# A change to a kernel

A Trainium2 kernel in raw Bass. Each change is traced through the code before it is run; then its result is given, and at the end why.

## The inputs

From the reference program:

~~~python
D_MODEL = 1024
BATCH = 1
SEQ = 1024
DEPTH = 2
GRID_W = 64
CTX_LEN = 256
D_MIX = D_MODEL
HEAD_DIM = 64
A_WIDTH = D_MIX // 2
A_HEADS = A_WIDTH // HEAD_DIM
A_KV_HEADS = A_HEADS // 4
A_GROUP = A_HEADS // A_KV_HEADS
B_WIDTH = D_MIX // 4
B_GROUPS = B_WIDTH // HEAD_DIM
CHUNK = 128
C_WIDTH = D_MIX // 4
C_HEADS = C_WIDTH // HEAD_DIM
C_QK_DIM = HEAD_DIM // 2
D_FF = 256 * ((8 * D_MODEL // 3 + 255) // 256)
CONV_W = 3
Q_BLOCK = 128
ROPE_THETA = 10000.0
EPS = 1e-6
N_MOD = 6
IN_SIZES = (A_WIDTH, A_KV_HEADS * HEAD_DIM, A_KV_HEADS * HEAD_DIM,
            B_WIDTH, B_WIDTH,
            C_WIDTH, C_WIDTH, C_WIDTH)
IN_SPLITS = tuple(int(s) for s in np.cumsum(IN_SIZES)[:-1])
D_IN = int(sum(IN_SIZES))
kernel_name = "hybrid_headgroup_dit_block"
_drawn_inputs = setup_inputs
def setup_inputs(seed: int = 0) -> dict:
    key = jax.random.key(seed)
    ks = jax.random.split(key, 26)
    nrm = lambda k, shp: jax.random.normal(k, shp, jnp.float32)
    L, D = DEPTH, D_MODEL
    return {
        "x": nrm(ks[0], (BATCH, SEQ, D)),
        "c": nrm(ks[1], (BATCH, D)),
        "ctx": nrm(ks[2], (BATCH, CTX_LEN, D)),
        "c_ctx": nrm(ks[3], (D,)),
        "w_mod": nrm(ks[4], (L, D, N_MOD * D)) * (0.5 * D ** -0.5),
        "b_mod": nrm(ks[5], (L, N_MOD * D)) * 0.01,
        "g_pre_mix": 1.0 + 0.02 * nrm(ks[6], (L, D)),
        "g_post_mix": 1.0 + 0.02 * nrm(ks[7], (L, D)),
        "w_in": nrm(ks[8], (L, D, D_IN)) * D ** -0.5,
        "gq_a": 1.0 + 0.02 * nrm(ks[9], (L, HEAD_DIM)),
        "gk_a": 1.0 + 0.02 * nrm(ks[10], (L, HEAD_DIM)),
        "gv_b": 1.0 + 0.02 * nrm(ks[11], (L, B_WIDTH)),
        "w_s": nrm(ks[12], (L, B_GROUPS, CHUNK, CHUNK)) * CHUNK ** -0.5,
        "b_s": nrm(ks[13], (L, B_GROUPS, CHUNK)) * 0.02,
        "lam_q1": nrm(ks[14], (L, C_QK_DIM)) * 0.1,
        "lam_k1": nrm(ks[15], (L, C_QK_DIM)) * 0.1,
        "lam_q2": nrm(ks[16], (L, C_QK_DIM)) * 0.1,
        "lam_k2": nrm(ks[17], (L, C_QK_DIM)) * 0.1,
        "g_sub_c": 1.0 + 0.02 * nrm(ks[18], (L, HEAD_DIM)),
        "w_out": nrm(ks[19], (L, D_MIX, D)) * D_MIX ** -0.5,
        "g_pre_ffn": 1.0 + 0.02 * nrm(ks[20], (L, D)),
        "g_post_ffn": 1.0 + 0.02 * nrm(ks[21], (L, D)),
        "w_up": nrm(ks[22], (L, D, 2 * D_FF)) * D ** -0.5,
        "w_conv": nrm(ks[23], (L, CONV_W, 2 * D_FF)) * CONV_W ** -0.5,
        "b_conv": nrm(ks[24], (L, 2 * D_FF)) * 0.02,
        "w_down": nrm(ks[25], (L, D_FF, D)) * D_FF ** -0.5,
    }
def setup_inputs(seed=0):
    import zlib
    import numpy as np
    out = dict(_drawn_inputs(seed))
    spreads = {}
    factors = {'g_pre_mix': 6.336,
     'g_post_mix': 6.464,
     'gq_a': 8.0,
     'gk_a': 8.0,
     'gv_b': 8.0,
     'b_s': 8.0,
     'lam_q1': 8.0,
     'lam_k1': 6.3,
     'lam_q2': 5.409,
     'lam_k2': 3.505,
     'g_sub_c': 55.915,
     'g_pre_ffn': 5.271,
     'g_post_ffn': 7.007,
     'b_conv': 5.467}
    for name, (base, spread) in spreads.items():
        noise = np.random.default_rng([zlib.crc32(name.encode()), seed]).standard_normal(out[name].shape)
        drawn = base * np.exp(spread * noise) if base else spread * noise
        out[name] = __import__('jax').numpy.asarray(drawn.astype(out[name].dtype))
    for name, factor in factors.items():
        out[name] = (out[name] * factor).astype(out[name].dtype)
    return out
~~~

## The kernel

This version passes the check below. Parts that the changes do not touch are left out, as marked.

~~~python
from contextlib import ExitStack
import numpy as np
import concourse.bass as bass
from concourse import mybir
F32 = mybir.dt.float32
F32R = mybir.dt.float32r
ALU = mybir.AluOpType
ACT = mybir.ActivationFunctionType
AX = mybir.AxisListType.X
P = 128
DEPTH = 2
D = 1024
SEQ = 1024
# ... lines 14 to 18 left out
BW = 256
# ... lines 20 to 27 left out
KD = D // P
CT = CTX_LEN // P
NT = (CTX_LEN + SEQ) // P
NF = DFF // P
# ... lines 32 to 43 left out
V_TAP = V_GFFN + KD
# ... lines 45 to 61 left out
    for width, at in ((HD, 0), (CD, HD)):
# ... lines 63 to 71 left out
def skewed(e, n, stages, ahead):
    last = max(lag for lag, _ in stages)
    assert ahead % 2 == 0 and n % 2 == 0 and ahead >= last
    for s in range(ahead):
# ... lines 76 to 78 left out
    with e.Fori(0, (n - ahead) // 2) as i:
        for u in range(2):
            for lag, stage in stages:
                stage(i * 2 + (ahead + u - lag), (u - lag) % 2)
# ... lines 83 to 113 left out
        at, end = arena[0], arena[0] + arena[1]
# ... lines 115 to 123 left out
    def sem(self, name):
        self.sems.append(self.nc.alloc_semaphore(f"{self.name}_{name}"))
        return self.sems[-1]
# ... lines 127 to 152 left out
class NormTurn:
    def __init__(self, ph, c, which, hT_d, t0):
        self.c, self.which, self.hT_d, self.t0 = c, which, hT_d, t0
        self.xn = ph.sb("xn", [P, 2, D])
        self.ss, self.ms, self.rs = (ph.sb(f"nt_{n}", [P, 2]) for n in ("ss", "ms", "rs"))
# ... lines 158 to 166 left out
        self.stored = [ph.sem("hT_stored0"), ph.sem("hT_stored1")]
    def credits(self, e, engine):
# ... lines 169 to 173 left out
        if engine == "sync":
            e.sem_inc(self.stored[0], 16)
            e.sem_inc(self.stored[1], 16)
    def scalar_norm(self, e, r, u, x):
        e.wait_ge(self.turned, r * 2 + 2)
        e.activation(self.xn[:, u, :], x, ACT.Square, scale=D ** -0.5, accum_out=self.ss[:, u:u + 1]).then_inc(self.ss_done, 1)
        e.wait_ge(self.rs_done, r + 1)
        e.mul(self.xn[:, u, :], x, self.rs[:, u:u + 1]).then_inc(self.xn_done, 1)
    def pool_norm(self, e, r, u):
        e.wait_ge(self.ss_done, r + 1)
        e.tensor_tensor(self.ms[:, u:u + 1], self.ss[:, u:u + 1], self.c.eps[:, 0:1], ALU.add).then_inc(self.ms_done, 1)
        e.wait_ge(self.ms_done, r + 1)
        e.tensor_tensor(self.rs[:, u:u + 1], self.ms[:, u:u + 1], self.c.minus_half[:, 0:1], ALU.pow).then_inc(self.rs_done, 1)
# ... lines 187 to 201 left out
    def scalar_hi(self, e, r, u, q, used=None):
        e.wait_ge(self.mod_done, r * 8 + 16)
        e.wait_ge(self.stored[u], q * 16 + 16)
# ... lines 205 to 210 left out
    def sync_store(self, e, r, u):
        e.wait_ge(self.lo_done, r + 3)
        e.dma_start(self.hT_d[r + self.t0], self.hs[:, u].bitcast(F32)).then_inc(self.stored[u], 16)
    def sync_end(self, e, n):
        for u in range(2):
            e.wait_ge(self.stored[u], 16 + 16 * (n // 2))
class Consts:
    pass
class Setup:
    def __init__(self, ph, l, c, inp):
# ... lines 221 to 225 left out
        self.zeroed, self.loaded, self.turned, self.vec_done, self.scaled, self.lam_done, self.exp_done = (
            ph.sem(f"s_{m}") for m in ("zeroed", "loaded", "turned", "vec_done", "scaled", "lam_done", "exp_done"))
        self.pieces = []
        for at, src in ((V_GMIX, inp["g_pre_mix"][l].rearrange("(r f) -> r f", f=P)),
                        (V_GFFN, inp["g_pre_ffn"][l].rearrange("(r f) -> r f", f=P)),
                        (V_TAP, inp["w_conv"][l].rearrange("w (r f) -> (w r) f", f=P)),
                        (V_BCONV, inp["b_conv"][l].rearrange("(r f) -> r f", f=P)),
                        (V_BS, inp["b_s"][l])):
# ... lines 234 to 244 left out
        for at, n, src in self.pieces:
# ... lines 246 to 261 left out
    def vector_rows(self, e):
        c = self.c
        e.wait_ge(self.loaded, 16 * self.n_loads)
        e.tensor_scalar(c.gk[:, :], c.gk[:, :], HD ** 0.5, None, ALU.mult).then_inc(self.scaled, 1)
        e.tensor_scalar(c.gsub[:, :], c.gsub[:, :], (1.0 - LAM_INIT[self.l]) * HD ** 0.5, None, ALU.mult).then_inc(self.scaled, 1)
# ... lines 267 to 275 left out
    def vector_ws(self, e):
        e.wait_ge(self.exp_done, 1)
        e.tensor_tensor(self.lam_dif[:, :], self.lam_exp[:, 1:2], self.lam_exp[:, 0:1], ALU.subtract).then_inc(self.scaled, 1)
        e.wait_ge(self.scaled, 3)
        e.tensor_scalar(self.c.minus_lam[:, :], self.lam_dif[:, :], LAM_INIT[self.l], None, ALU.subtract).then_inc(self.scaled, 1)
        e.wait_ge(self.turned, 2)
        e.tensor_copy(self.c.wsT[:, :, :], self.turn[:, :, :]).then_inc(self.scaled, 1)
class Modulation:
    CW, GRP = 512, 4
    NG = N_MOD * D // (CW * GRP)
    USES = {0: (("shift", 0, 0), ("scale", 0, 2)), 1: (("gate", 2, 0), ("shift", 1, 2)), 2: (("scale", 1, 0), ("gate", 5, 2))}
    def __init__(self, ph, cs, inp, mod_d, groups, ring, accs, one_bank=False):
# ... lines 288 to 294 left out
        self.acc = ph.ps("m_acc", [P, accs, self.CW])
        self.turn = self.acc[:, 0, :].rearrange("p (b f) -> p b f", f=P) if one_bank else ph.ps("m_turn", [P, 4, P])[:, :, :]
        self.w_in = [ph.sem(f"m_w_in{i}") for i in range(ring)]
        self.w_used, self.rows_done, self.turned, self.ab_done = (ph.sem(f"m_{m}") for m in ("w_used", "rows_done", "turned", "ab_done"))
        self.stored = {gi: ph.sem(f"m_stored{gi}") for gi, (_, g) in enumerate(groups) if any(kind == "gate" for kind, _, _ in self.USES[g])}
# ... lines 300 to 315 left out
    def chunk(self, e, n):
        gi, k = n // KD, n % KD
        l, g = self.groups[gi]
        acc = self.acc[:, gi % self.accs, :]
        if k == 0:
# ... lines 321 to 327 left out
            for j in range(self.GRP):
                r = (l * self.NG + g) * self.GRP + j
                e.matmul(acc[32 * j:32 * j + 32, :], self.sel[0:24, r, :], self.bias[0:24, :], start=True, stop=False)
        e.wait_ge(self.w_in[n % self.ring], 16 * (n // self.ring + 1))
        for j in range(self.GRP):
            ins = e.matmul(acc[32 * j:32 * j + 32, :], self.cs[0].act[:, k, :], self.wm[:, n % self.ring, j, :],
                           start=False, stop=(k == KD - 1))
        ins.then_inc(self.w_used, 1)
    def rows_out(self, e, gi):
        e.wait_ge(self.w_used, KD * (gi + 1))
        if gi >= 2:
            e.wait_ge(self.turned, gi - 1)
            if gi - 2 in self.stored:
                e.wait_ge(self.stored[gi - 2], 64)
        e.tensor_copy(self.rows[:, gi % 2, :], self.acc[:, gi % self.accs, :]).then_inc(self.rows_done, 1)
# ... lines 343 to 349 left out
    def to_ab(self, e, gi):
# ... lines 351 to 354 left out
        for kind, which, j in self.USES[g]:
            if kind == "gate":
                continue
            for v in range(2):
                src, dst = cols[:, j:j + 2, :, v], c.ab[:, v, which, 0 if kind == "scale" else 1, :].rearrange("p (j b) -> p j b", b=4)
                if kind == "scale":
# ... lines 361 to 364 left out
    def store(self, e, gi):
        l, g = self.groups[gi]
        for kind, m, j0 in self.USES[g]:
            if kind == "gate":
                e.wait_ge(self.rows_done, gi + 1)
                for v in range(2):
                    for j in range(2):
                        at = m * D + j * self.CW
                        e.dma_start(self.mod_d[l, v:v + 1, at:at + self.CW],
                                    self.rows[32 * (j0 + j) + v:32 * (j0 + j) + v + 1, gi % 2, :]).then_inc(self.stored[gi], 16)
    def end(self, e):
        for done in self.stored.values():
# ... lines 377 to 430 left out
def pre_phase(nc, cs, inp, mod_d, ql):
    with Phase(nc, "pre") as ph:
# ... lines 433 to 439 left out
        def _(e):
            for v, src in ((LATV, inp["c"].rearrange("b d -> (b d)")), (CTXV, inp["c_ctx"])):
                e.dma_start(cond[:, :, v], src.rearrange("(k p) -> p k", p=P), allow_slow_non_contiguous=True).then_inc(cond_in, 16)
            ql.load_x(e, 0)
            for i in range(ql.HEAD // 2):
                ql.load_w(e, i)
            for n in range(KD):
                m.load(e, n)
            for i in range(ql.HEAD // 2, KD // 2):
                ql.load_w(e, i)
            ql.load_x(e, 1)
        @block.scalar
        def _(e):
# ... lines 453 to 458 left out
            ql.square(e, 0)
            for k in range(ql.HEAD):
                ql.split_hi(e, k)
            ql.norm(e, 0)
            s.scalar(e)
        @block.gpsimd
        def _(e):
# ... lines 466 to 471 left out
            ql.stats(e, 0)
# ... lines 473 to 483 left out
        def _(e):
            e.wait_ge(ident_in, 16)
            m.select(e)
            for k in range(ql.HEAD):
                ql.split_lo(e, k)
# ... lines 489 to 499 left out
    e.tensor_tensor(out, a, b, ALU.add).then_inc(done, 1)
class QueryLoads:
    HEAD = 4
    def __init__(self, nc, ph, l, c, x_of, w_in, tiles):
        self.c, self.x_of, self.tiles, self.w_v = c, x_of, tiles, w_in.rearrange("(k p) c -> p k c", p=P)
        place = QW_AT
        def at(name, shape, dt=F32, keep=False):
            nonlocal place
            tile = nc.alloc_sbuf_tensor_at(f"qw{l}_{name}", shape, dt, offset=place)
            if not keep:
                place += -(-4 * int(np.prod(shape[1:])) // 32) * 32
# ... lines 511 to 520 stand in the diff
    def load_x(self, e, i):
        e.dma_start(self.x[:, i % 2, :], self.x_of(self.tiles[i])).then_inc(self.x_in[i % 2], 16)
# ... lines 523 to 533 stand in the diff
        e.wait_ge(self.ss_done, i + 1)
        e.tensor_tensor(self.ms[:, u:u + 1], self.ss[:, u:u + 1], self.c.eps[:, 0:1], ALU.add).then_inc(self.stat_done, 1)
        e.wait_ge(self.stat_done, 2 * i + 1)
        e.tensor_tensor(self.rs[:, u:u + 1], self.ms[:, u:u + 1], self.c.minus_half[:, 0:1], ALU.pow).then_inc(self.stat_done, 1)
    def norm(self, e, i):
        u = i % 2
        e.wait_ge(self.ss_done, i + 1)
        e.wait_ge(self.stat_done, 2 * i + 2)
        e.mul(self.x[:, u, :], self.x[:, u, :], self.rs[:, u:u + 1]).then_inc(self.xn_done, 1)
    def split_hi(self, e, k):
        e.wait_ge(self.w_loaded[k // 2], 48)
# ... lines 545 to 548 left out
def front_phase(nc, l, c, ql, hT_d, q_d, y_d, rope_in, tiles, n_queries, ahead, kl):
    N, NQ = len(tiles), n_queries
    with Phase(nc, f"fr{l}") as ph:
        w_hi, w_lo, w_lo_done, x, xn_done = ql.w_hi, ql.w_lo, ql.w_lo_done, ql.x, ql.xn_done
# ... lines 553 to 557 left out
        junk, vn, ob = ph.sb("junk", [P, BW]), ph.sb("vn", [P, 2, BW]), ph.sb("ob", [P, 2, BW])
# ... lines 559 to 576 left out
        pa, pc, rq_done, rv_done = ph.sem("pa"), ph.sem("pc"), ph.sem("rq_done"), ph.sem("rv_done")
        sc_done, vn_done = ph.sem("sc_done"), ph.sem("vn_done")
        turned, evac, ob_done = ph.sem("q_turned"), ph.sem("q_evac"), ph.sem("ob_done")
        q_stored = [ph.sem("q_stored0"), ph.sem("q_stored1")]
        ob_stored = [ph.sem("ob_stored0"), ph.sem("ob_stored1")]
        block = ph.ctx.enter_context(nc.Block())
        def stream(i):
            return CTXV if tiles[i] < CT else LATV
        def bank(i, g):
            return (5 * i + g) % 3
        @block.sync
# ... lines 588 to 593 stand in the diff
                e.dma_start(hT_d[tiles[i]], hs[:, i % 2].bitcast(F32)).then_inc(h_stored[i % 2], 16)
            def store_q(i):
                u, b = i % 2, tiles[i] // 2
                e.wait_ge(evac, 4 * i + 2)
                e.dma_start(q_d[b, u], qs[:, u, 0:8, :].bitcast(F32)).then_inc(q_stored[u], 16)
                e.wait_ge(evac, 4 * i + 4)
                for pr in range(2):
                    e.dma_start(q_d[b, 2 + pr].rearrange("p (s t) f -> p t s f", t=2)[:, u],
                                qs[:, u, 8 + 4 * pr:12 + 4 * pr, :].bitcast(F32)).then_inc(q_stored[u], 16)
            def store_ob(i):
                e.wait_ge(ob_done, i + 1)
                e.dma_start(y_d[tiles[i], :, AH * HD:AH * HD + BW], ob[:, i % 2, :]).then_inc(ob_stored[i % 2], 16)
            e.dma_start(rope[:, :, :, :], rope_in.rearrange("t p a w -> p t a w")).then_inc(rope_in_s, 16)
            for i in range(N + 2):
                if i < N:
                    store_h(i)
                if i + 2 < N:
                    load_x(i + 2)
                if i == NQ:
                    e.wait_ge(p_done[2], NQ)
                    for r in range(2):
                        e.wait_ge(h_stored[r], 16)
                        kl.load_h(e, r)
                if 0 <= i - 1 < NQ:
                    store_q(i - 1)
# ... lines 619 to 629 left out
        def _(e):
# ... lines 631 to 643 left out
            def evac_b(i):
# ... lines 645 to 651 left out
                    e.wait_ge(sqv_done, i)
                e.activation(junk[:, :], gu[:, u, BW:], ACT.Square, scale=BW ** -0.5, accum_out=ssv[:, u:u + 1]).then_inc(sqv_done, 1)
            def evac_c(i):
                e.wait_ge(p_done[2], i + 1)
                if i >= 2:
                    e.wait_ge(pc, PC * (i - 2) + 1)
                e.copy(raw[:, i % 2, AH * HD:], qp[:, 2, 0:2 * CH * CD]).then_inc(ev[2], 1)
            def queries_out(i, g):
                u = i % 2
                e.wait_ge(turned, 5 * i + g + 1)
                if g == 0 and i >= 2:
# ... lines 663 to 671 stand in the diff
            for k in range(ql.HEAD if ahead else 2, KD):
                ql.split_hi(e, k)
            for i in range(N):
                if 0 <= i - 1 < NQ:
                    evac_c(i - 1)
                if i + 1 < N:
                    ql.square(e, i + 1)
                    ql.norm(e, i + 1)
                if i < NQ:
                    evac_a(i)
# ... lines 682 to 703 left out
        def _(e):
# ... lines 705 to 716 left out
                e.tensor_tensor(rq[:, :], msq[:, :], c.minus_half[:, 0:AH], ALU.pow).then_inc(rq_done, 1)
            def post_c(i):
                u, at = i % 2, PC * i
                e.wait_ge(ev[2], i + 1)
                if i:
                    e.wait_ge(pc, at)
                if i >= 2:
                    e.wait_ge(sc_done, 2 * (i - 2) + 2)
                e.tensor_tensor(qc[:, :, :], raw[:, u, AH * HD:].rearrange("p (s d) -> p s d", d=CD),
                                c.scale_c[:, 0:1].unsqueeze(2).broadcast_to([P, 2 * CH, CD]), ALU.mult).then_inc(pc, 1)
# ... lines 727 to 734 stand in the diff
                    stats_v(i - 1)
                if i + 1 < N:
                    ql.stats(e, i + 1)
                if 0 <= i - 1 < NQ:
                    post_c(i - 1)
                if i < NQ:
                    stats_q(i)
        @block.tensor
        def _(e):
            def turn_h(i, h):
# ... lines 745 to 808 left out
        def _(e):
# ... lines 810 to 830 left out
            def rotate_q(i):
                at, h, wide, t = PA * i, HD // 2, [P, AH, HD], tiles[i]
# ... lines 833 to 867 left out
                    e.wait_ge(turned, 5 * (i - 2) + 5)
                e.scalar_tensor_tensor(out=vn[:, u, :], in0=gu[:, u, BW:], scalar=rv[:, u:u + 1], in1=c.gv[:, :],
                                       op0=ALU.mult, op1=ALU.mult).then_inc(vn_done, 1)
            def gate_b(i):
                u = i % 2
                e.wait_ge(turned, 5 * i + 5)
                if i >= 2:
                    e.wait_ge(ob_stored[u], 16 * (i // 2))
                for g in range(BG):
                    ins = e.scalar_tensor_tensor(out=ob[:, u, g * HD:(g + 1) * HD], in0=tp[:, bank(i, 4), g // 2, (g % 2) * HD:(g % 2 + 1) * HD],
                                                 scalar=c.vec[:, V_BS + g:V_BS + g + 1], in1=gu[:, u, g * HD:(g + 1) * HD],
                                                 op0=ALU.add, op1=ALU.mult)
                ins.then_inc(ob_done, 1)
            if not ahead:
                ql.split_lo(e, 0)
            for h in range(2):
                modulate(0, h)
                lo(0, h)
            for k in range(ql.HEAD if ahead else 1, KD):
                ql.split_lo(e, k)
            e.wait_ge(rope_in_s, 16)
            for i in range(N + 2):
                if 0 <= i - 2 < NQ:
                    gate_b(i - 2)
                if 0 <= i - 1 < NQ:
                    values_b(i - 1)
# ... lines 894 to 919 left out
        for a, b, at in KV_COLS:
# ... lines 921 to 929 left out
def kv_phase(nc, l, c, kl, hT_d, rope_in, fq=None, mod_of=None):
    N = NT
    CHUNK_AT = {1: (0, 1), 2: (2, 3), 3: (4, 5), 4: (6, 7), 5: (None, 8), 6: (9, 10), 7: (11, 12), 8: (13, 14), 9: (15, None)}
    with Phase(nc, f"kv{l}") as ph:
# ... lines 934 to 954 left out
        pow_done = ph.sem("pow_done")
# ... lines 956 to 1006 left out
        def _(e):
# ... lines 1008 to 1019 left out
            def stats_k(r):
                e.wait_ge(post, r * POST + 2)
                e.tensor_tensor(msk[:, :], ssk[:, :], c.eps_hd[:, 0:AKV], ALU.add).then_inc(pow_done, 1)
                e.wait_ge(pow_done, r * 2 + 1)
                e.tensor_tensor(rk[:, :], msk[:, :], c.minus_half[:, 0:AKV], ALU.pow).then_inc(pow_done, 1)
# ... lines 1025 to 1074 left out
        def _(e):
            def post_k(r):
# ... lines 1077 to 1084 left out
                e.wait_ge(pow_done, r * 2 + 2)
# ... lines 1086 to 1125 left out
def attention_phase(nc, l, c, name, b0, blocks, n_keys, q_d, y_d, stage, fq, late_of=None, ahead=None):
# ... lines 1127 to 1155 left out
    with Phase(nc, f"{name}{l}") as ph:
# ... lines 1157 to 1193 left out
        pow_done = ph.sem("pow_done")
# ... lines 1195 to 1225 left out
        def over_blocks(e, step, more=None, tail=None):
# ... lines 1227 to 1240 left out
            for n in range(LAST - STEPS):
# ... lines 1242 to 1244 left out
                if ahead and tail:
# ... lines 1246 to 1251 left out
        def _(e):
# ... lines 1253 to 1280 left out
            if ahead:
# ... lines 1282 to 1286 left out
                ahead.first(e)
# ... lines 1288 to 1392 left out
        def _(e):
# ... lines 1394 to 1445 left out
            def norm_c(i, unit):
                at = count(i, unit, UNITS, FC, 0)
                e.wait_ge(pow_done, count(i, unit, UNITS, 2, 2))
# ... lines 1449 to 1472 left out
            over_blocks(e, step, late and late.vector, ahead and ahead.vector_tail)
        @block.gpsimd
        def _(e):
# ... lines 1476 to 1494 left out
            def stats(i, unit):
                e.wait_ge(finC, count(i, unit, UNITS, FC, 4))
                e.tensor_tensor(msc[:, :], ssc[:, :], c.eps_hd[:, 0:4], ALU.add).then_inc(pow_done, 1)
                e.wait_ge(pow_done, count(i, unit, UNITS, 2, 1))
                e.tensor_tensor(rc[:, :], msc[:, :], c.minus_half[:, 0:4], ALU.pow).then_inc(pow_done, 1)
            def step(s, item):
# ... lines 1501 to 1503 left out
                if n % UNIT == 4 and item(n // UNIT - 1, UNITS):
                    stats(*item(n // UNIT - 1, UNITS))
            over_blocks(e, step)
        @block.scalar
        def _(e):
            def exp_a(i, n):
# ... lines 1510 to 1515 left out
                e.activation(prA[:, n % 4, :], S[:, 0, 0:NK], ACT.Exp, bias=nmA[:, n % 2:n % 2 + 1], scale=1.0,
                             accum_out=rsumA[:, unit, s:s + 1]).then_inc(expA, 1)
            def exp_c(i, n):
# ... lines 1519 to 1527 left out
                e.activation(prC[:, k % 2, :] if sub == 0 else prC2[:, :], S[:, 1, 0:NK], ACT.Exp, bias=nmC[:, n % 2:n % 2 + 1],
                             scale=1.0, accum_out=rsumC[:, unit, s:s + 1]).then_inc(expC, 1)
# ... lines 1530 to 1568 left out
            over_blocks(e, step, late and late.scalar, ahead and ahead.scalar_tail)
def latent_attention_phase(nc, l, c, name, b0, blocks, n_keys, q_d, y_d, stage, fq, ahead):
# ... lines 1571 to 1599 left out
    with Phase(nc, f"{name}{l}") as ph:
# ... lines 1601 to 1630 left out
        sq_done, pow_done, nrm_done = ph.sem("sq_done"), ph.sem("pow_done"), ph.sem("nrm_done")
# ... lines 1632 to 1659 left out
        def _(e):
# ... lines 1661 to 1683 left out
            ahead.first(e)
# ... lines 1685 to 1801 left out
        def _(e):
# ... lines 1803 to 1858 left out
            def squares_c(v):
# ... lines 1860 to 1862 left out
                e.tensor_tensor(sq[:, :, :], oc[:, :, :], oc[:, :, :], ALU.mult).then_inc(sq_done, 1)
            def sums_c(v):
                e.wait_ge(sq_done, 2 * v + 1)
                if v:
                    e.wait_ge(pow_done, 2 * v)
                e.tensor_reduce(ssc[:, :], sq[:, :, :], AX, ALU.add).then_inc(sq_done, 1)
            def norm_c(v):
                e.wait_ge(sq_done, 2 * v + 2)
                e.wait_ge(pow_done, 2 * v + 2)
# ... lines 1872 to 1877 left out
            for n in range(END):
# ... lines 1879 to 1905 left out
                ahead.vector_tail(e, n - NS)
        @block.gpsimd
        def _(e):
# ... lines 1909 to 1925 left out
            def stats(v):
                e.wait_ge(sq_done, 2 * v + 2)
                if v:
                    e.wait_ge(nrm_done, 2 * v)
                e.tensor_tensor(msc[:, :], ssc[:, :], c.eps_hd[:, 0:4], ALU.add).then_inc(pow_done, 1)
                e.wait_ge(pow_done, 2 * v + 1)
                e.tensor_tensor(rc[:, :], msc[:, :], c.minus_half[:, 0:4], ALU.pow).then_inc(pow_done, 1)
            for n in range(END):
                if octet_at(n, 15) is not None:
                    stats(octet_at(n, 15))
# ... lines 1936 to 1938 left out
        def _(e):
            def exp_a(n):
# ... lines 1941 to 1944 left out
                e.activation(prA[:, n % 4, :], prA[:, n % 4, :], ACT.Exp, bias=nmA[:, n % 4:n % 4 + 1], scale=-1.0,
                             accum_out=rsumA[:, u % 4, n % 4:n % 4 + 1]).then_inc(expA, 1)
            def exp_c(n):
# ... lines 1948 to 1953 left out
                e.activation(p, p, ACT.Exp, bias=nmC[:, n % 6:n % 6 + 1], scale=-1.0,
# ... lines 1955 to 1979 left out
            for n in range(END):
# ... lines 1981 to 1993 left out
                ahead.scalar_tail(e, n - NS)
class OutLoads:
    def __init__(self, nc, ph, l, inp, y_d, t0):
        self.y_d, self.t0 = y_d, t0
        self.y = nc.alloc_sbuf_tensor_at(f"wo{l}_y", [P, 2, D], F32, offset=Y_AT)
        self.y_in = [ph.sem(f"wo{l}_y_in{u}") for u in range(2)]
        self.raw = nc.alloc_sbuf_tensor_at(f"wo{l}_w_raw", [P, KD, D], F32, offset=WO_AT)
        self.lo = nc.alloc_sbuf_tensor_at(f"wo{l}_w_lo", [P, KD, D], F32R, offset=WO_AT)
        self.hi = nc.alloc_sbuf_tensor_at(f"wo{l}_w_hi", [P, KD, D], F32R, offset=WO_AT + 4 * KD * D)
# ... lines 2003 to 2005 left out
    def first(self, e):
        for u in range(2):
            e.dma_start(self.y[:, u, :], self.y_d[self.t0 + u]).then_inc(self.y_in[u], 16)
# ... lines 2009 to 2038 left out
def gates(ph, inp, mod_d, l, which_gate, g_name, G, g):
    g_in, g_done = ph.sem("gates_in"), ph.sem("gates_done")
    rows = mod_d[l].rearrange("v (m f) -> m v f", f=D)[which_gate]
# ... lines 2042 to 2051 left out
def mix_out_phase(nc, l, c, t0, inp, mod_d, y_d, x_of, xs_d, hT, wo, up, hv=None):
    N, LAG = NT - t0, 2
    HALF = N // 2
    with Phase(nc, f"mo{l}") as ph:
        w_hi, w_lo = wo.hi, wo.lo
        hf = ph.sb("hf", [P, KD, P])
        G = ph.sb("G", [P, 2, D])
        gates_sync, gates_vector = gates(ph, inp, mod_d, l, GATE_MIX, "g_post_mix", G, hf[:, :, :].rearrange("p k f -> p (k f)"))
        x, xn = ph.sb("x", [P, 2, D]), ph.sb("xn", [P, 2, D])
        ys = ph.sb("ys", [P, 2, 2, KD, P], F32R)
        assert ph.next_place() == Y_AT
        ph.sb("y_place", [P, 2, D])
        y, y_in = wo.y, wo.y_in
        yT, op, hp = ph.ps("yT", [P, KD, P]), ph.ps("op", [P, 2, D]), ph.ps("hT_turn", [P, KD, P])
        sso, mso, rso, ssx, msx, rsx = (ph.sb(m, [P, 2]) for m in ("sso", "mso", "rso", "ssx", "msx", "rsx"))
        x_in, x_stored = ([ph.sem(f"{m}{u}") for u in range(2)] for m in ("x_in", "x_stored"))
# ... lines 2068 to 2074 left out
        def stream(i):
            return CTXV if i + t0 < CT else LATV
        @block.sync
        def _(e):
            def load_y(i):
                if i >= 2:
                    e.wait_ge(y_turned, 2 * (i - 2) + 2)
                e.dma_start(y[:, i % 2, :], y_d[i + t0]).then_inc(y_in[i % 2], 16)
            def load_x(i):
                if i >= 2:
                    e.wait_ge(x_stored[i % 2], 16 * (i // 2))
                    e.wait_ge(xn_done, i - 1)
                e.dma_start(x[:, i % 2, :], x_of(i + t0)).then_inc(x_in[i % 2], 16)
            def store(i):
                e.wait_ge(sum_done, i + 1)
                e.dma_start(xs_d[i + t0], x[:, i % 2, :]).then_inc(x_stored[i % 2], 16)
# ... lines 2091 to 2109 left out
            for u in range(2):
                e.wait_ge(x_stored[u], 16 * (N // 2))
        @block.scalar
        def _(e):
# ... lines 2114 to 2118 left out
            def square_o(i):
# ... lines 2120 to 2123 left out
                e.activation(xn[:, u, :], op[:, u, :], ACT.Square, scale=D ** -0.5, accum_out=sso[:, u:u + 1]).then_inc(sqo_done, 1)
            def square_x(i):
                u = i % 2
                e.wait_ge(sum_done, i + 1)
                e.activation(xn[:, u, :], x[:, u, :], ACT.Square, scale=D ** -0.5, accum_out=ssx[:, u:u + 1]).then_inc(sqx_done, 1)
            def norm(i):
                u = i % 2
                e.wait_ge(sqx_done, i + 1)
                e.wait_ge(stx_done, 2 * i + 2)
                e.mul(xn[:, u, :], x[:, u, :], rsx[:, u:u + 1]).then_inc(xn_done, 1)
# ... lines 2134 to 2145 left out
            for i in range(N + LAG):
# ... lines 2147 to 2158 left out
                if 0 <= i - 1 < N:
                    norm(i - 1)
# ... lines 2161 to 2176 left out
        def _(e):
            def stats(i, sums, means, roots, squared, done):
                u = i % 2
                e.wait_ge(squared, i + 1)
                e.tensor_tensor(means[:, u:u + 1], sums[:, u:u + 1], c.eps[:, 0:1], ALU.add).then_inc(done, 1)
                e.wait_ge(done, 2 * i + 1)
                e.tensor_tensor(roots[:, u:u + 1], means[:, u:u + 1], c.minus_half[:, 0:1], ALU.pow).then_inc(done, 1)
# ... lines 2184 to 2187 left out
            for i in range(N):
                stats(i, sso, mso, rso, sqo_done, sto_done)
                stats(i, ssx, msx, rsx, sqx_done, stx_done)
# ... lines 2191 to 2299 left out
def ffn_phase(nc, l, c, t0, inp, mod_d, hT, up_first, xs_d, out_of, nxt):
    n = NT - t0
    TOKS = n * P
    SEGS = [(0, CTX_LEN), (CTX_LEN, TOKS)] if t0 == 0 else [(0, TOKS)]
# ... lines 2304 to 2308 left out
    REGION_TAPS = [[(side, max(ra, a + 1) if side == 0 else max(ra, a), min(rb, b) if side == 0 else min(rb, b - 1))
                    for side in (0, 2) for a, b in SEGS if a < rb and b > ra] for ra, rb in REGIONS]
    with Phase(nc, f"ff{l}") as ph:
        w_up, w_down = inp["w_up"][l], inp["w_down"][l]
        acc = ph.sb("acc", [P, n, D])
        tz = [ph.sb("t_gate", [P, TOKS]), ph.sb("t_value", [P, TOKS])]
        d_raw = ph.sb("d_raw", [P, D])
        if ph.next_place() < U_AT:
            ph.sb("gap", [P, (U_AT - ph.next_place()) // 4])
        assert ph.next_place() == U_AT
        u_raw, u_hi, u_lo = up_first.raw, up_first.hi, up_first.lo
# ... lines 2320 to 2326 stand in the diff
        dn = ph.ps("dn", [P, 2, 512])
        x = [ph.sb("x", [P, D])[:, :], tz[1][:, 0:D]]
        G = u_raw[:, :, :, :].rearrange("p s k c -> p s (k c)")
        gates_sync, gates_vector = gates(ph, inp, mod_d, l, GATE_FFN, "g_post_ffn", G, d_raw[:, :])
        u_in, d_in = [ph.sem("u_in_gate"), ph.sem("u_in_value")], ph.sem("d_in")
        u_hi_done, d_hi_done = ph.sem("u_hi_done"), ph.sem("d_hi_done")
        u_lo_done = ph.sem("u_lo_done")
        d_lo_done = ph.sem("d_lo_done")
        up_done = ph.sem("up_done")
        mid_done = ph.sem("mid_done")
        conv = ph.sem("conv")
# ... lines 2338 to 2343 left out
        kept_in = [ph.sem(f"kept_in{i}") for i in range(2)]
# ... lines 2345 to 2356 left out
        def _(e):
# ... lines 2358 to 2366 left out
                load_down(j)
            load_down(NF - 1)
            e.dma_start(x[0], xs_d[t0]).then_inc(x_in[0], 16)
            e.wait_ge(u_lo_done, 2 + 2 * NF)
            e.wait_ge(d_lo_done, 1 + NF)
            gates_sync(e)
            e.wait_ge(a_lo_part, len(REGIONS))
            e.dma_start(x[1], xs_d[t0 + 1]).then_inc(x_in[1], 16)
            e.wait_ge(up_part, 2 * len(REGIONS))
            nxt.load_w(e, 0)
            nxt.load_w(e, 1)
# ... lines 2378 to 2393 stand in the diff
            for t in range(n):
                e.wait_ge(sq_done, t + 1)
# ... lines 2396 to 2401 stand in the diff
            e.sem_inc(dn_done, UNITS)
            def up(j):
                for s in range(2):
                    e.wait_ge(u_lo_done, j * 2 + (s + 3))
                    e.wait_ge(conv, j * CONV + (s + 1) * TAPS)
                    for i, (a, b) in enumerate(CHUNKS):
                        for k in range(KD):
                            ins = product(e, z[s][:, a:b], (u_hi[:, s, k, :], u_lo[:, s, k, :]),
                                          (hT[:, 0, k, a:b], hT[:, 1, k, a:b]), k == 0, k == KD - 1)
                    ins.then_inc(up_done, 1)
            def up_last(j):
# ... lines 2413 to 2444 left out
        def _(e):
# ... lines 2446 to 2449 left out
            def middle(j, s):
# ... lines 2451 to 2453 left out
                e.activation(tz[s][:, :], z[s][:, 0:TOKS], ACT.Identity,
                             scale=c.vec[:, bass.ds(j + (V_TAP + 2 * NF + s * NF), 1)],
                             bias=c.vec[:, bass.ds(j + (V_BCONV + s * NF), 1)]).then_inc(mid_done, 1)
            def step(j, u, q, more):
# ... lines 2458 to 2462 left out
                e.activation(tz[0][:, :], tz[0][:, :], ACT.Silu).then_inc(silu_done, 1)
# ... lines 2464 to 2467 left out
                e.copy(a_hi[:, u], tz[0][:, :]).then_inc(a_hi_done, 1)
            e.sem_inc(u_hi_done, 2)
            def last_step(j, u, q):
                for r, (ra, rb) in enumerate(REGIONS):
                    for s in range(2):
# ... lines 2473 to 2475 left out
                        e.activation(tz[s][:, ra:rb], z[s][:, ra:rb], ACT.Identity,
                                     scale=c.vec[:, j + V_TAP + 2 * NF + s * NF:j + V_TAP + 2 * NF + s * NF + 1],
                                     bias=c.vec[:, j + V_BCONV + s * NF:j + V_BCONV + s * NF + 1]).then_inc(mid_part, 1)
                    e.wait_ge(tap_part, taps_before(r, 1))
                    e.activation(tz[0][:, ra:rb], tz[0][:, ra:rb], ACT.Silu).then_inc(silu_part, 1)
                    if r == 0:
                        e.wait_ge(dn_done, q * UNITS + UNITS)
                        e.wait_ge(d_in, j * 16 + 16)
                        e.copy(d_hi[:, u], d_raw[:, :]).then_inc(d_hi_done, 1)
                    e.wait_ge(gated_part, r + 1)
                    e.copy(a_hi[:, u, ra:rb], tz[0][:, ra:rb]).then_inc(a_hi_part, 1)
            steps(e, step)
            last_step(NF - 1, 1, NF // 2 - 1)
            e.wait_ge(a_lo_part, len(REGIONS))
            for t in range(n):
                e.wait_ge(acc_done, 2 + (NF // 2 - 1) * UNITS + 2 * t + 2)
# ... lines 2492 to 2497 stand in the diff
            e.sem_inc(d_lo_done, 1)
            e.sem_inc(conv, CONV)
            e.sem_inc(a_lo_done, 1)
            e.sem_inc(acc_done, 2)
            def split_up(j, s):
                e.wait_ge(u_hi_done, j * 2 + (s + 1))
                e.tensor_tensor(u_lo[:, s], u_raw[:, s], u_hi[:, s], ALU.subtract).then_inc(u_lo_done, 1)
            def tap(j, s, i):
                side, (a, b) = (0, 2)[i // len(SEGS)], SEGS[i % len(SEGS)]
                if i == 0:
# ... lines 2508 to 2510 left out
                out = tz[s][:, a + 1:b] if side == 0 else tz[s][:, a:b - 1]
# ... lines 2512 to 2514 left out
            def gate(j):
                e.wait_ge(conv, j * CONV + 2 * CONV)
                e.wait_ge(silu_done, j + 1)
                e.tensor_tensor(tz[0][:, :], tz[0][:, :], tz[1][:, :], ALU.mult).then_inc(gated, 1)
            def accumulate(q, m):
# ... lines 2520 to 2523 left out
                out = acc[:, t, 512 * half:512 * half + 512]
# ... lines 2525 to 2528 left out
            def split_a(j, u):
                e.wait_ge(a_hi_done, j + 1)
                e.tensor_tensor(a_lo[:, u], tz[0][:, :], a_hi[:, u], ALU.subtract).then_inc(a_lo_done, 1)
# ... lines 2532 to 2552 left out
            def last_step(j, u, q):
                for r, (ra, rb) in enumerate(REGIONS):
                    for s in range(2):
                        e.wait_ge(mid_part, 2 * r + s + 1)
                        for i, (side, a, b) in enumerate(REGION_TAPS[r]):
# ... lines 2558 to 2561 left out
                            e.scalar_tensor_tensor(out=tz[s][:, a:b], in0=src, scalar=c.vec[:, at:at + 1], in1=tz[s][:, a:b],
# ... lines 2563 to 2565 left out
                    e.tensor_tensor(tz[0][:, ra:rb], tz[0][:, ra:rb], tz[1][:, ra:rb], ALU.mult).then_inc(gated_part, 1)
# ... lines 2567 to 2569 left out
                    e.tensor_tensor(a_lo[:, u, ra:rb], tz[0][:, ra:rb], a_hi[:, u, ra:rb], ALU.subtract).then_inc(a_lo_part, 1)
# ... lines 2571 to 2573 left out
            def residual(t):
                e.wait_ge(pow_done, 2 * t + 2)
                e.scalar_tensor_tensor(out=acc[:, t, :], in0=acc[:, t, :], scalar=rs[:, t:t + 1],
                                       in1=G[:, CTXV if t + t0 < CT else LATV, :], op0=ALU.mult, op1=ALU.mult).then_inc(scaled, 1)
                e.wait_ge(scaled, t + 1)
                e.wait_ge(x_in[t % 2], 16 * (t // 2 + 1))
                e.tensor_tensor(acc[:, t, :], acc[:, t, :], x[t % 2], ALU.add).then_inc(added, 1)
# ... lines 2581 to 2593 left out
class Halves:
    K = KD // 2
    T = SEQ // 2
    def __init__(self, nc, ph, outer, l, inp):
        K, T = self.K, self.T
        at = outer.next_place()
        self.raw = outer.sb("raw", [P, KD, SEQ])
        self.acc = nc.alloc_sbuf_tensor_at(f"{outer.name}_acc", [P, SEQ // P, D], F32, offset=at)
# ... lines 2602 to 2669 left out
def ffn_halves_phase(nc, l, c, inp, mod_d, hv, xs_d, out_of):
    N, T, K, LAST = SEQ // P, SEQ // 2, KD // 2, NF - 1
# ... lines 2672 to 2676 left out
    with Phase(nc, f"ff{l}") as ph:
# ... lines 2678 to 2681 left out
        tz = [ph.sb("t_gate", [P, SEQ]), ph.sb("t_value", [P, SEQ])]
        a_hi, a_lo = ph.sb("a_hi", [P, SEQ], F32R), ph.sb("a_lo", [P, SEQ], F32R)
        d_raw, d_hi, d_lo = ph.sb("d_raw", [P, D]), ph.sb("d_hi", [P, D], F32R), ph.sb("d_lo", [P, D], F32R)
        ss, ms, rs = (ph.sb(m, [P, N]) for m in ("ss", "ms", "rs"))
        zg, zv, ze = ph.ps("z_gate", [P, SEQ]), ph.ps("z_value", [P, SEQ]), ph.ps("z_extra", [P, T])
        z = [zg, zv]
        one, value, extra = tz[0][:, 0:T], tz[0][:, T:SEQ], tz[1][:, T:SEQ]
        dn = ph.ps("dn", [P, 3, 512])
        acc, raw = hv.acc, hv.raw
        free = hv.free
        x = [nc.alloc_sbuf_tensor_at(f"ff{l}_x{t}", [P, D], F32, offset=free + 4 * D * t) for t in range(N)]
        G = nc.alloc_sbuf_tensor_at(f"ff{l}_G", [P, D], F32, offset=free + 4 * D * N)
        g = nc.alloc_sbuf_tensor_at(f"ff{l}_g", [P, D], F32, offset=free + 4 * D * (N + 1))
# ... lines 2695 to 2702 left out
        sq_done, pow_done, scaled, added, stored = (ph.sem(m) for m in ("sq_done", "pow_done", "scaled", "added", "stored"))
# ... lines 2704 to 2720 left out
        def _(e):
# ... lines 2722 to 2739 left out
            e.dma_start(G[:, :], mod_d[l].rearrange("v (m f) -> m v f", f=D)[GATE_FFN][LATV].partition_broadcast(P)).then_inc(g_in, 16)
# ... lines 2741 to 2743 left out
            for t in range(N):
                e.wait_ge(added, t + 1)
                e.dma_start(out_of(t + CT), acc[:, t, :]).then_inc(stored, 16)
            e.wait_ge(stored, 16 * N)
        @block.gpsimd
        def _(e):
# ... lines 2750 to 2779 left out
            for t in range(N):
                e.wait_ge(sq_done, t + 1)
                e.tensor_tensor(ms[:, t:t + 1], ss[:, t:t + 1], c.eps[:, 0:1], ALU.add).then_inc(pow_done, 1)
                e.wait_ge(pow_done, 2 * t + 1)
                e.tensor_tensor(rs[:, t:t + 1], ms[:, t:t + 1], c.minus_half[:, 0:1], ALU.pow).then_inc(pow_done, 1)
# ... lines 2785 to 2842 left out
        def _(e):
# ... lines 2844 to 2848 left out
            def affine(j, s, a, b):
                return e.activation(tz[s][:, a:b], z[s][:, a:b], ACT.Identity,
                                    scale=c.vec[:, bass.ds(j + (V_TAP + 2 * NF + s * NF), 1)],
# ... lines 2852 to 2873 left out
            def silu(j):
                e.wait_ge(conv, j * 4 + 4)
                e.activation(tz[0][:, :], tz[0][:, :], ACT.Silu).then_inc(silu_done, 1)
# ... lines 2877 to 2881 left out
            def gated_hi(j):
# ... lines 2883 to 2885 left out
                e.copy(a_hi[:, :], tz[0][:, :]).then_inc(a_hi_done, 1)
# ... lines 2887 to 2898 left out
            def region_silu(r):
                ra, rb = REGIONS[r]
                e.wait_ge(tap_part, 8 * r + (4 if r == 0 else 0))
                e.activation(tz[0][:, ra:rb], tz[0][:, ra:rb], ACT.Silu).then_inc(silu_part, 1)
            def region_hi(r):
# ... lines 2904 to 2907 left out
                e.copy(a_hi[:, ra:rb], tz[0][:, ra:rb]).then_inc(a_hi_part, 1)
# ... lines 2909 to 2950 left out
            for t in range(N):
                e.wait_ge(acc_done, LAST * M + 2 * t + 2)
                if t:
                    e.wait_ge(sq_done, t)
                e.activation(tz[0][:, :], acc[:, t, :], ACT.Square, scale=D ** -0.5, accum_out=ss[:, t:t + 1]).then_inc(sq_done, 1)
        @block.vector
        def _(e):
# ... lines 2958 to 2982 left out
            def tap(j, s, side, a, b):
# ... lines 2984 to 2986 left out
                return e.scalar_tensor_tensor(out=tz[s][:, a:b], in0=src, scalar=c.vec[:, bass.ds(at, 1)], in1=tz[s][:, a:b],
# ... lines 2988 to 2993 left out
            def gate(j):
                e.wait_ge(silu_done, j + 1)
                e.tensor_tensor(tz[0][:, :], tz[0][:, :], tz[1][:, :], ALU.mult).then_inc(gated, 1)
            def gated_lo(j):
                e.wait_ge(a_hi_done, j + 1)
                e.tensor_tensor(a_lo[:, :], tz[0][:, :], a_hi[:, :], ALU.subtract).then_inc(a_lo_done, 1)
            def accumulate(j, m):
# ... lines 3001 to 3004 left out
                out = acc[:, t, 512 * half:512 * half + 512]
# ... lines 3006 to 3016 left out
            def region_gate(r):
# ... lines 3018 to 3020 left out
                e.tensor_tensor(tz[0][:, ra:rb], tz[0][:, ra:rb], tz[1][:, ra:rb], ALU.mult).then_inc(gated_part, 1)
            def region_lo(r):
                ra, rb = REGIONS[r]
                e.wait_ge(a_hi_part, r + 1)
                e.tensor_tensor(a_lo[:, ra:rb], tz[0][:, ra:rb], a_hi[:, ra:rb], ALU.subtract).then_inc(a_lo_part, 1)
# ... lines 3026 to 3080 left out
            def residual(t):
                e.wait_ge(pow_done, 2 * t + 2)
                e.scalar_tensor_tensor(out=acc[:, t, :], in0=acc[:, t, :], scalar=rs[:, t:t + 1], in1=G[:, :],
                                       op0=ALU.mult, op1=ALU.mult).then_inc(scaled, 1)
                e.wait_ge(scaled, t + 1)
                e.wait_ge(x_in[t], 16)
                e.tensor_tensor(acc[:, t, :], acc[:, t, :], x[t][:, :], ALU.add).then_inc(added, 1)
# ... lines 3088 to 3099 left out
def hybrid_block_kernel(nc, inp, out, probe=None):
    mod_d = nc.dram_tensor("mod_d", (DEPTH, 2, N_MOD * D), F32, kind="Internal").ap()
    xs_d = nc.dram_tensor("xs_d", (NT, P, D), F32, kind="Internal").ap()
    hT_d = nc.dram_tensor("hT_d", (NT, P, 2, KD, P), F32, kind="Internal").ap()
    q_d = nc.dram_tensor("q_d", (NT // 2, 4, P, 8, P), F32, kind="Internal").ap()
    y_d = nc.dram_tensor("y_d", (NT, P, D), F32, kind="Internal").ap()
# ... lines 3106 to 3108 left out
    with Phase(nc, "c") as ph:
# ... lines 3110 to 3125 left out
        for l, c in enumerate(cs):
            last = l == DEPTH - 1
            t0 = CT if last else 0
            x_of = (lambda t: xs_d[t]) if l else first_layer_tile(ctx_v, x_v)
            tiles = list(range(t0, NT)) + list(range(t0))
            with Phase(nc, f"st{l}") as outer:
                stage = (outer.next_place(), 4 * KD * KV_N)
                kl = KeyLoads(nc, outer, inp["w_in"][l], hT_d, tiles)
                with Phase(nc, f"qw{l}") as weights:
                    assert weights.next_place() == QW_AT
                    weights.sb("place", [P, (QW_END - QW_AT) // 4])
                    if l == 0:
                        ql = QueryLoads(nc, loads, l, c, x_of, inp["w_in"][l], tiles)
                        pre_phase(nc, cs, inp, mod_d, ql)
                    front_phase(nc, l, c, ql, hT_d, q_d, y_d, inp["rope"], tiles, NT - t0, l == 0, kl)
                with Phase(nc, f"keys{l}") as keys:
# ... lines 3142 to 3144 left out
                    wo = OutLoads(nc, loads, l, inp, y_d, t0)
# ... lines 3146 to 3151 left out
            with Phase(nc, f"h{l}") as outer:
                if last:
                    hv = Halves(nc, loads, outer, l, inp)
                    mix_out_phase(nc, l, c, t0, inp, mod_d, y_d, x_of, xs_d, None, wo, None, hv)
# ... lines 3156 to 3158 left out
                hT = outer.sb("hT", [P, 2, KD, (NT - t0) * P], F32R)
                mix_out_phase(nc, l, c, t0, inp, mod_d, y_d, x_of, xs_d, hT, wo, up)
                ql = QueryLoads(nc, loads, l + 1, cs[l + 1], lambda t: xs_d[t], inp["w_in"][l + 1], list(range(CT, NT)) + list(range(CT)))
                ffn_phase(nc, l, c, t0, inp, mod_d, hT, up, xs_d, lambda t: xs_d[t], ql)
_INS = ["x", "c", "ctx", "c_ctx", "w_mod", "b_mod", "g_pre_mix", "g_post_mix", "w_in", "gq_a", "gk_a", "gv_b", "w_s", "b_s",
        "lam_q1", "lam_k1", "lam_q2", "lam_k2", "g_sub_c", "w_out", "g_pre_ffn", "g_post_ffn", "w_up", "w_conv", "b_conv", "w_down"]
def kernel(**inputs):
# ... lines 3166 to 3171 left out
    for name, a in host.items():
        arrays[f"in_{name}_dram"] = a
        inp[name] = nc.dram_tensor(f"in_{name}_dram", a.shape, mybir.dt.from_np(a.dtype), kind="ExternalInput").ap()
    out = nc.dram_tensor("out_0_dram", (1, SEQ, D), F32, kind="ExternalOutput").ap()
# ... lines 3176 to 3178 left out
~~~

## The check

Each version is built for the chip and then run in the instruction-level simulator with its race detector on. The run must end, and the outputs must be finite and agree with the reference within bounds. A version can fail by a data race, a semaphore race, a deadlock, NaN or inf, wrong values, a read of memory that it has not written, or a refusal by the build. The simulator fills memory that was never written with NaN and refuses most reads of bytes that still belong to an earlier tile.

## Change 1, to the kernel above

~~~diff
--- before.py
+++ after.py
@@ -511,10 +511,11 @@
             assert place <= QW_END
             return tile
         self.x = at("x", [P, 2, D])
+        self.ss, self.ms, self.rs = (at(f"n_{m}", [P, 2]) for m in ("ss", "ms", "rs"))
         self.w_raw = at("w_raw", [P, KD, Q_N], keep=True)
         self.w_lo, self.w_hi = at("w_lo", [P, KD, Q_N], F32R), at("w_hi", [P, KD, Q_N], F32R)
         self.sqj = at("sqj", [P, D])
-        self.ss, self.ms, self.rs = (at(f"n_{m}", [P, 2]) for m in ("ss", "ms", "rs"))
+        self.x_stored = ph.sem(f"qw{l}_x_stored")
         self.x_in, self.w_loaded = [ph.sem(f"qw{l}_x_in{i}") for i in range(2)], [ph.sem(f"qw{l}_w_loaded{i}") for i in range(KD // 2)]
         self.w_hi_done, self.w_lo_done = ph.sem(f"qw{l}_w_hi_done"), ph.sem(f"qw{l}_w_lo_done")
         self.ss_done, self.stat_done, self.xn_done = ph.sem(f"qw{l}_ss_done"), ph.sem(f"qw{l}_stat_done"), ph.sem(f"qw{l}_xn_done")
@@ -523,11 +524,11 @@
     def load_w(self, e, i):
         for a, b, at in Q_COLS:
             e.dma_start(self.w_raw[:, 2 * i:2 * i + 2, at:at + b - a], self.w_v[:, 2 * i:2 * i + 2, a:b]).then_inc(self.w_loaded[i], 16)
-    def square(self, e, i):
+    def square(self, e, i, junk=None):
         e.wait_ge(self.x_in[i % 2], 16 * (i // 2) + 16)
         if i:
             e.wait_ge(self.ss_done, i)
-        e.activation(self.sqj[:, :], self.x[:, i % 2, :], ACT.Square, scale=D ** -0.5,
+        e.activation(self.sqj[:, :] if junk is None else junk, self.x[:, i % 2, :], ACT.Square, scale=D ** -0.5,
                      accum_out=self.ss[:, i % 2:i % 2 + 1]).then_inc(self.ss_done, 1)
     def stats(self, e, i):
         u = i % 2
@@ -588,6 +589,8 @@
         def _(e):
             def load_x(i):
                 e.wait_ge(h_turned, 2 * (i - 2) + 2)
+                if l:
+                    e.wait_ge(ql.x_stored, 16 * (N - 2))
                 ql.load_x(e, i)
             def store_h(i):
                 e.wait_ge(lo_done, 2 * i + 2)
@@ -663,9 +666,7 @@
                     e.wait_ge(q_stored[u], 48 * (i // 2))
                 e.copy(qs[:, u, 4 * g:4 * g + 4, :], tp[:, bank(i, g)]).then_inc(evac, 1)
             if not ahead:
-                ql.square(e, 0)
                 ql.split_hi(e, 0)
-                ql.norm(e, 0)
                 ql.split_hi(e, 1)
             for h in range(2):
                 hi(0, h)
@@ -727,8 +728,6 @@
                 e.wait_ge(pc, at + 1)
                 rope_steps(e, pc, at + 1, qc[:, :, :], qcr[:, u], ca[:, :, :], cb[:, :, :],
                            rope[:, tiles[i], 0, HD:], rope[:, tiles[i], 1, HD:], 2 * CH, CD)
-            if not ahead:
-                ql.stats(e, 0)
             e.wait_ge(rope_in_s, 16)
             for i in range(N + 1):
                 if 0 <= i - 1 < NQ:
@@ -2320,7 +2319,7 @@
         ph.sb("u_place", [P, 3, 2, KD, P])
         ss, ms, rs = (ph.sb(m, [P, n]) for m in ("ss", "ms", "rs"))
         x_in = [ph.sem("x_in0"), ph.sem("x_in1")]
-        sq_done, pow_done, scaled, added, stored = (ph.sem(m) for m in ("sq_done", "pow_done", "scaled", "added", "stored"))
+        sq_done, pow_done, scaled, added = (ph.sem(m) for m in ("sq_done", "pow_done", "scaled", "added"))
         d_hi, d_lo = ph.sb("d_hi", [P, 2, D], F32R), ph.sb("d_lo", [P, 2, D], F32R)
         z = [ph.ps("z_gate", [P, 1536]), ph.ps("z_value", [P, 1536])]
         a_hi, a_lo = ph.sb("a_hi", [P, 2, TOKS], F32R), ph.sb("a_lo", [P, 2, TOKS], F32R)
@@ -2378,16 +2377,15 @@
             for t in range(n):
                 e.wait_ge(added, t + 1)
                 kept = t + t0 in nxt.tiles[0:2]
-                e.dma_start(out_of(t + t0), acc[:, t, :]).then_inc(kept_in[nxt.tiles.index(t + t0)] if kept else stored, 16)
+                e.dma_start(out_of(t + t0), acc[:, t, :]).then_inc(kept_in[nxt.tiles.index(t + t0)] if kept else nxt.x_stored, 16)
                 if t + 2 < n:
                     e.dma_start(x[t % 2], xs_d[t + 2 + t0]).then_inc(x_in[t % 2], 16)
-                if t in (3, 6):
+                if t in (3, 7):
                     nxt.load_w(e, t // 3 + 1)
                 if t == 5:
                     for i in range(2):
                         e.wait_ge(kept_in[i], 16)
                         nxt.load_x(e, i)
-            e.wait_ge(stored, 16 * (n - 2))
         @block.gpsimd
         def _(e):
             e.memset(acc[:, 0:n, :], 0.0).then_inc(zeroed, 1)
@@ -2396,6 +2394,8 @@
                 e.tensor_tensor(ms[:, t:t + 1], ss[:, t:t + 1], c.eps[:, 0:1], ALU.add).then_inc(pow_done, 1)
                 e.wait_ge(pow_done, 2 * t + 1)
                 e.tensor_tensor(rs[:, t:t + 1], ms[:, t:t + 1], c.minus_half[:, 0:1], ALU.pow).then_inc(pow_done, 1)
+                if t == n - 1:
+                    nxt.stats(e, 0)
         @block.tensor
         def _(e):
             e.sem_inc(up_done, 2)
@@ -2492,6 +2492,9 @@
                 if t:
                     e.wait_ge(sq_done, t)
                 e.activation(tz[0][:, 0:D], acc[:, t, :], ACT.Square, scale=D ** -0.5, accum_out=ss[:, t:t + 1]).then_inc(sq_done, 1)
+            e.wait_ge(sq_done, n)
+            nxt.square(e, 0, tz[0][:, 0:D])
+            nxt.norm(e, 0)
         @block.vector
         def _(e):
             e.sem_inc(u_lo_done, 4)
~~~

### Trace

1. The diff in order.
   - `QueryLoads`: `ss`, `ms`, `rs` move from behind `sqj` to between `x` and `w_raw`. A semaphore `x_stored` is added.
   - `square` takes an optional `junk` output.
   - Front sync `load_x` waits for `ql.x_stored` at `16 * (N - 2)` when `l` is nonzero.
   - Front scalar drops `square(0)` and `norm(0)`, and front pool drops `stats(0)`, all for `not ahead`.
   - `ffn_phase` drops its semaphore `stored`. Eight output stores now increment `nxt.x_stored`, `load_w` at t=6 moves to t=7, and the closing `e.wait_ge(stored, 16 * (n - 2))` goes.
   - FFN pool gains `nxt.stats(e, 0)`. FFN scalar gains `nxt.square(e, 0, tz[0][:, 0:D])` and `nxt.norm(e, 0)`.

2. Placement. `x` takes 8192 bytes. Each of the three statistics takes 8 bytes rounded to 32, so `w_raw`, `w_lo` and `w_hi` move up by 96 bytes. The sum of sizes is unchanged, so `assert place <= QW_END` gives the same answer. `w_raw` with `keep=True` still shares its start with `w_lo`. The width of the query columns is 512 + 512 + 256 = 1280, so `w_raw` is 8 * 1280 * 4 = 40960 bytes and `w_hi` the same. No space refusal follows.

3. Load index after the move: t=3 gives `3 // 3 + 1` = 2, t=7 gives `7 // 3 + 1` = 3. Pairs 0 and 1 are loaded before. All four pairs are loaded once, so `w_loaded[k // 2]` still reaches 48.

4. Count of `x_stored`. In layer 0, n = 10 and `nxt.tiles` is 2..9, 0, 1. Kept tiles are 2 and 3. Tiles 0, 1, 4, 5, 6, 7, 8, 9 give 8 * 16 = 128. The front wait has N = 10, so 16 * 8 = 128. All increments are needed, so no subset can meet it. That wait orders the DRAM reads of `xs_d` for tiles 4 onward behind their stores. Tiles 2 and 3 are ordered by `kept_in` at t=5. The semaphore side closes.

5. Can the moved norm hang? Scalar waits `sq_done` at 10, which its own squares supply. `nxt.square` waits `x_in[0]` at 16, from `nxt.load_x(e, 0)` at t=5, which needs `added` 6 and the first kept store. `added` comes from vector `residual`, needing pool `pow_done`, and pool adds `nxt.stats` only after its t=9 pow. Pool then waits `ss_done` 1 from scalar, does add and pow, and `stat_done` becomes 2. Scalar `norm` waits for 1 and 2. No cycle exists.

6. Front counts after that: i=0 calls `ql.square(e, 1)`, waiting `ss_done` 1, already present. `stats(1)` waits `stat_done` 3 after its own add. `norm(1)` waits 4. `xn_done` was 1 from tile 0. The sequence of values is the old one.

7. New operands. `tz[0][:, 0:D]` is [P, 1024] fp32 SBUF, the same view as the squares before it, and `sq_done` n separates the two writes. The other residual buffer is `tz[1]`, not `tz[0]`. The pool operations are SBUF only. `nxt.c.eps` and `minus_half` belong to the layer 1 constants. Their fill is in lines left out, and the verdict does not rest on it. The new `ss` bytes are written after `acc_done` has reported all down products, hence after the up products have read `hT`.

8. Now the removed closing wait. Question: who else kept the SBUF source of the stores alive? The store is `e.dma_start(out_of(t + t0), acc[:, t, :])`. For t=9 it is issued after `added` 10, reads `acc[:, 9, :]`, and increments only `nxt.x_stored`. The old `stored` wait held sync in the phase until 128. In the new code sync leaves right after issuing that DMA. The Trainium skill's page on DMA says that data is known to have moved only when the full completion count is reached, so leaving the queue position behind proves nothing about the read of `acc`.

9. What writes there next? `acc` is allocated in `Phase(nc, f"ff{l}")` and spans 10 * 4096 = 40960 bytes directly behind `hT`, which is 2 * 8 * 1280 * 4 = 81920 bytes. Both phases end with layer 0. Layer 1 then lays over the same low area the `st1` buffers, the query block (8192 + 96 + 40960 + 40960 + 4096 = 94304 bytes) and the front buffers above it. `stage` alone is 4 * 8 * KV_N. With KV_N = 768 that is 24576 bytes. If the query block begins 24576 to 40960 bytes above the `hT` start, `w_hi` covers 73824 to 131168 over that spread, against `acc` at 81920 to 122880. The exact `QW_AT` is in a line left out, but the block and what follows it fill this range.

10. Do the front writers wait? Scalar begins with `ql.split_hi(e, 0)` and `ql.split_hi(e, 1)`, waiting `w_loaded`, not `x_stored`. Later `for k in range(... 2, KD)` writes the remaining `w_hi`. Those `w_loaded` increments come from other DMAs, and the Trainium skill states that nothing orders DMAs across the 16 engines. The rope DMA also starts on sync with no wait. The sole consumer of `x_stored` is `load_x(2)`, behind `store_h(0)` and `h_turned` 2. It orders later loads into `x`, and cannot order writes of `w_hi` or front buffers issued earlier on other engines.

11. Could a phase exit supply the order? `Phase` exit lines are left out. An engine barrier at the end of a `Block` joins instruction streams. Some printed phases nevertheless close with explicit DMA waits, as `e.wait_ge(x_stored[u], 16 * (N // 2))` in `mix_out_phase` and `e.wait_ge(stored, 16 * N)` in `ffn_halves_phase`, which points to the barrier not covering DMAs.

12. Weighing. The counts, the moved norm and the DRAM order hold. The remaining hazard is a write over `acc` while a store may still read it, with no semaphore in between. The forecast is that the race detector reports it, unless the hidden placement or exit code separates the two.

Verdict before the run: it fails with a data race (chance of passing: 36 in 100).

### Result

The version read memory that it had not written, or went out of bounds.

~~~text
RuntimeError: Attempt to read data for sbuf tensor ff0_acc (id: 186) accessed memory that's potentially conflicting with
  - fr1_hf (line 106, 
~~~

## Trying a fix

Step 8 found this fault: the removed wait let sync leave while stores still read `ff0_acc` (id 186). The read now meets `fr1_hf`, a front buffer rather than step 9's `w_hi`; line 106 belongs to `fr1_hf`. The message is cut there.

~~~diff
--- before.py
+++ after.py
@@ -2387,4 +2387,5 @@
                         e.wait_ge(kept_in[i], 16)
                         nxt.load_x(e, i)
+            e.wait_ge(nxt.x_stored, 16 * (n - 2))
         @block.gpsimd
         def _(e):
~~~

With n = 10 the wait asks for 128, exactly what the eight stores outside `kept_in` supply, so every read of `acc` ends before the phase does. The two kept stores are awaited at t=5. The front wait, also 128, stays satisfied, and no space is added. No cycle arises, since all stores are issued first. The remaining risk is a fault in the early norm or the shifted placement that this message hid. Chance of passing: 88 in 100.

The patched version passed the check.

The run confirms that the closing wait at 128 clears the refusal and that the check finds no second fault; the patched version was not run on a chip. The patch cures the fault and keeps the early norm. It gives up the overlap of the last stores with the next phase and leaves the wait in `load_x` redundant. A wait ahead of the front's first writes over the bytes of `acc` would be another place.

## Why change 1 failed

The deciding rule is on the Trainium skill's DMA page: only the full semaphore count shows that a transfer has landed. Reuse of a store's source is safe once it is ordered behind that count. Before the change, the phase's closing wait gave this protection.

By that rule a chip could be harmed too: a store could send overwritten bytes to `xs_d`. Chip behaviour: not run.

The trace in hindsight. Steps 8 to 10 reached the real cause. Step 12 went wrong in the class: "The forecast is that the race detector reports it". It assumed that an overwrite of a live DMA source must surface as a data race. The check's own text says that the simulator also refuses a read of bytes that belong to another tile, and the result is such a refusal, not a report of the race detector.

Step 10 named `w_hi`, the rope DMA and "front buffers", and step 9 supported `w_hi` only with an assumed range for the start of the query block. No step visited the buffer that the message names. The calls `hi(0, h)` and `modulate(0, h)` start the front's work on the first tile and should have been listed beside `split_hi`. Their bodies and the placement of `hf` are in lines left out, so that `hf` lies over `acc` is known from the message alone.

Step 10 also calls `load_x(2)` the sole consumer of `x_stored`. Every `load_x(i)` of the front has the wait; `load_x(2)` is only the first to reach it.

The counts in steps 2 and 4 hold on recount: 96 bytes, and 8 * 16 = 128.

To carry over. When a change moves a phase's closing DMA wait into the next phase, check that every write over the SBUF bytes which those DMAs use is ordered after it. If another phase's tensor has already written a DMA's SBUF source when the DMA reads it, expect this simulator to refuse the read under the tile-ownership rule.
